# A change to a kernel

A Trainium2 kernel in Tile. Each change is traced through the code before it is run; then its result is given, and at the end why.

## The inputs

From the reference program:

~~~python
D_MODEL = 1024
BATCH = 1
SEQ = 256
DEPTH = 2
MEM_LEN = 256
RMS_EPS = 1e-6
ROPE_THETA = 500000.0
ROPE_FRACTION = 4
Q_BLOCK = 128
MOBA_HEADS = 6
MOBA_DIM = 64
MOBA_BLOCK = 256
MOBA_TOPK = 3
MOBA_Q_BLOCK = 64
DIFF_HEADS = 4
DIFF_QK_DIM = 32
DIFF_V_DIM = 64
SB_HEADS = 6
SB_DIM = 64
XATTN_HEADS = 4
XATTN_DIM = 128
MOBA_W = MOBA_HEADS * MOBA_DIM
DIFF_QK_W = DIFF_HEADS * 2 * DIFF_QK_DIM
DIFF_W = DIFF_HEADS * DIFF_V_DIM
SB_W = SB_HEADS * SB_DIM
D_MIX = MOBA_W + DIFF_W + SB_W
IN_SPLIT_SIZES = (MOBA_W, MOBA_W, MOBA_W, MOBA_W,
                  DIFF_QK_W, DIFF_QK_W, DIFF_W, DIFF_W,
                  SB_W, SB_W, SB_W, SB_W)
D_IN = 4 * MOBA_W + 2 * DIFF_QK_W + 2 * DIFF_W + 4 * SB_W
XATTN_W = XATTN_HEADS * XATTN_DIM
kernel_name = "hybrid_moba_diff_stickbreak_memxattn"
_drawn_inputs = setup_inputs
def setup_inputs(seed: int = 0) -> dict:
    key = jax.random.key(seed)
    ks = jax.random.split(key, 20)
    f32 = jnp.float32
    def w(k, shape, fan_in):
        return jax.random.normal(k, shape, f32) * (fan_in ** -0.5)
    def gain(k, shape):
        return 1.0 + 0.02 * jax.random.normal(k, shape, f32)
    offsets = jax.random.randint(ks[2], (BATCH, 1), 0, 4096, dtype=jnp.int32)
    positions = offsets + jnp.arange(SEQ, dtype=jnp.int32)[None, :]
    return {
        "x": jax.random.normal(ks[0], (BATCH, SEQ, D_MODEL), f32),
        "mem": jax.random.normal(ks[1], (BATCH, MEM_LEN, D_MODEL), f32),
        "positions": positions,
        "attn_norm_g": gain(ks[3], (DEPTH, D_MODEL)),
        "w_in": w(ks[4], (DEPTH, D_MODEL, D_IN), D_MODEL),
        "w_out": w(ks[5], (DEPTH, D_MIX, D_MODEL), D_MIX),
        "diff_lambda_q1": 0.1 * jax.random.normal(ks[6], (DEPTH, DIFF_QK_DIM), f32),
        "diff_lambda_k1": 0.1 * jax.random.normal(ks[7], (DEPTH, DIFF_QK_DIM), f32),
        "diff_lambda_q2": 0.1 * jax.random.normal(ks[8], (DEPTH, DIFF_QK_DIM), f32),
        "diff_lambda_k2": 0.1 * jax.random.normal(ks[9], (DEPTH, DIFF_QK_DIM), f32),
        "diff_head_norm_g": gain(ks[10], (DEPTH, DIFF_V_DIM)),
        "xattn_norm_g": gain(ks[11], (DEPTH, D_MODEL)),
        "mem_norm_g": gain(ks[12], (DEPTH, D_MODEL)),
        "w_xq": w(ks[13], (DEPTH, D_MODEL, XATTN_W), D_MODEL),
        "w_xkv": w(ks[14], (DEPTH, D_MODEL, 2 * XATTN_W), D_MODEL),
        "w_xo": w(ks[15], (DEPTH, XATTN_W, D_MODEL), XATTN_W),
        "final_norm_g": gain(ks[16], (D_MODEL,)),
    }
def setup_inputs(seed=0):
    import zlib
    import numpy as np
    out = dict(_drawn_inputs(seed))
    spreads = {}
    factors = {'attn_norm_g': 3.625,
     'diff_lambda_q1': 8.0,
     'diff_lambda_k1': 3.314,
     'diff_lambda_k2': 4.37,
     'diff_head_norm_g': 7.868,
     'xattn_norm_g': 8.0,
     'mem_norm_g': 8.0,
     'final_norm_g': 2.857}
    for name, (base, spread) in spreads.items():
        noise = np.random.default_rng([zlib.crc32(name.encode()), seed]).standard_normal(out[name].shape)
        drawn = base * np.exp(spread * noise) if base else spread * noise
        out[name] = __import__('jax').numpy.asarray(drawn.astype(out[name].dtype))
    for name, factor in factors.items():
        out[name] = (out[name] * factor).astype(out[name].dtype)
    return out
~~~

## The kernel

This version passes the check below.

~~~python
import math
from contextlib import ExitStack, nullcontext
import numpy as np
import concourse.bass as bass
import concourse.tile as tile
from concourse import mybir
from concourse._compat import with_exitstack
from concourse.masks import make_identity
F32 = mybir.dt.float32
R = mybir.dt.float32r
I32 = mybir.dt.int32
AF = mybir.ActivationFunctionType
OP = mybir.AluOpType
AX = mybir.AxisListType
PS = bass.MemoryType.PSUM
DEPTH = 2
KT = 8
NEG = -1.0e30
EPS = 1e-6
INV = [1.0, 0.193922758102417, 0.03760603070259094, 0.00729266507551074,
       0.001414213445968926, 0.00027424818836152554, 5.3182957344688475e-05, 1.0313385246263351e-05,
       1.0, 0.03760603070259094, 0.001414213445968926, 5.3182957344688475e-05]
_C = dict(mq=0, mk=384, mv=768, mg=1152, dq=1536, dk=1792, dv=2048, dg=2304,
          sq=2560, sk=2944, sv=3328, sg=3712)
def _r(name, a, b):
    return list(range(_C[name] + a, _C[name] + b))
IN_GROUPS = {
    "W0": _r("sq", 0, 384) + _r("sk", 0, 128),
    "M": _r("sk", 128, 384) + _r("sv", 128, 384),
    "T3": _r("mv", 0, 384) + _r("sv", 0, 128),
    "T0": _r("dq", 0, 256) + _r("dk", 0, 256),
    "T1": _r("mq", 0, 384) + _r("mk", 0, 128),
    "T2": _r("mk", 128, 384) + _r("dv", 0, 256),
    "W2": _r("sg", 0, 384) + _r("dg", 0, 128),
    "W3": _r("dg", 128, 256) + _r("mg", 0, 384),
}
OUT_ORDER = [5, 6, 7, 3, 4, 0, 1, 2]
GATE_CHUNK = {"W2": [5, 6, 7, 3], "W3": [4, 0, 1, 2]}
LAYER = [(g, i) for g in ("W2", "W3", "W0", "M", "T0", "T3", "T2", "T1", "K") for i in range(4)]
LAYER += [("O0", 0), ("O0", 1), ("O1", 0), ("O1", 1), ("O0", 2), ("O1", 2), ("O0", 3), ("O1", 3)]
LAYER += [(g, i) for g in ("XQ", "V") for i in range(4)] + [(g, i) for i in range(2) for g in ("XO0", "XO1")]
ORDER = [(l, g, i) for l in range(DEPTH) for g, i in LAYER]
N_GRAN = {"O0": 4, "O1": 4, "XQ": 4, "K": 4, "V": 4, "XO0": 2, "XO1": 2}
N_GRAN.update({g: 4 for g in IN_GROUPS})
JOB_SHARE = 900.0
SB_WAIT, SB_PACE = 8000, 9000
DIFF_WAIT, DIFF_PACE, COMBINE_WAIT = 5000, 5000, 2500
MOBA_WAIT, MOBA_PACE, MOBA_NEXT = 4000, 6000, 700
XO_AHEAD = 4
X_WAIT, PT_WAIT, ROPE_WAIT = 4500, 1500, 5500
NORM_WAIT, FIRST_NORM, DN_AFTER = 12500, 17000, 6000
GAINS = dict(attn=0, xattn=16, mem=32)
LOOKAHEAD = 5
WARM = 18
PT_LAST = 2200
MIX_NORM = 14000
RSTD_WAIT = 2900, 2900
class Trunk:
    def __init__(self, ctx, tc, xT, memT, pos, gains, gfin, lam, hng, w, out):
        self.tc, self.nc = tc, tc.nc
        self.xT, self.memT, self.pos, self.gains_d, self.gfin_d, self.lam_d, self.hng_d, self.w, self.out = (
            xT, memT, pos, gains, gfin, lam, hng, w, out)
        P = lambda name, bufs=1, **k: ctx.enter_context(tc.tile_pool(name=name, bufs=bufs, **k))
        self.const = P("const")
        self.res = P("res")
        self.act = P("act")
        self.wp = P("wp")
        self.work = P("work", 2)
        self.ps = P("ps", 8, space=PS)
        self.now, self.jobs = 0.0, []
        self.stream = ORDER
        self.loaded = {}
        self.n_loaded = 0
    def bank(self):
        return self.ps.tile([128, 512], F32, name="bank")
    def job(self, gen, after=0.0):
        j = [self.now + after, gen]
        self.jobs.append(j)
        return j
    def _step(self, j):
        try:
            pe, wait = next(j[1])
            self.now += pe
            j[0] = self.now + wait
        except StopIteration:
            self.jobs.remove(j)
    def tick(self, ns):
        self.now += ns
        done = 0.0
        for j in list(self.jobs):
            if j[0] <= self.now and done < JOB_SHARE:
                t = self.now
                self._step(j)
                done += self.now - t
    def finish(self, *js):
        for j in js:
            while j in self.jobs:
                first = min((x for x in js if x in self.jobs), key=lambda x: x[0])
                self._step(first)
    def urgent(self):
        return self.tc.high_priority(offset=400)
    def tables(self, name):
        self.tc.keep_in_program_order(self.nc.scalar.preload_act_table_set(name))
    def load_next(self, parts=1, after=None):
        nc = self.nc
        key = self.stream[self.n_loaded]
        raw = self.wp.tile([128, 1024], F32, name="wraw", bufs=5)
        hi = self.wp.tile([128, 1024], R, name="whi", bufs=6)
        lo = self.wp.tile([128, 1024], R, name="wlo", bufs=6)
        n = 1024 // parts
        for i in range(parts):
            c = slice(i * n, i * n + n)
            nc.sync.dma_start(raw[:, c], self.w[self.n_loaded][:, c])
            if after:
                after.pop(0)()
            with self.urgent() if parts > 1 else nullcontext():
                nc.scalar.activation(hi[:, c], raw[:, c], AF.Copy)
                nc.vector.tensor_tensor(lo[:, c], raw[:, c], hi[:, c].bitcast(F32), OP.subtract)
        self.loaded[key] = (hi, lo)
        self.n_loaded += 1
    def gran(self, l, g, i):
        at = self.stream.index((l, g, i))
        while self.n_loaded < min(at + 1 + LOOKAHEAD, len(self.stream)):
            self.load_next()
        hi, lo = self.loaded[l, g, i]
        return hi.rearrange("p (k n) -> p k n", k=2), lo.rearrange("p (k n) -> p k n", k=2)
    def split(self, src, hi, lo):
        self.nc.scalar.activation(hi, src, AF.Copy)
        self.nc.vector.tensor_tensor(lo, src, hi.bitcast(F32), OP.subtract)
    def constants(self):
        nc, C = self.nc, self.const
        self.ident = C.tile([128, 128], F32, name="ident")
        make_identity(nc, self.ident)
        self.identR = C.tile([128, 128], R, name="identR")
        nc.gpsimd.tensor_copy(self.identR, self.ident)
        self.ones = C.tile([128, 1], F32, name="ones")
        nc.vector.memset(self.ones, 1.0)
        tmp = C.tile([128, 256], F32, name="ctmp")
        self.cmask = C.tile([128, 384], F32, name="cmask")
        nc.gpsimd.memset(self.cmask, 0.0)
        for c in (0, 256):
            nc.gpsimd.affine_select(self.cmask[:, c:c + 128], self.cmask[:, c:c + 128], [[-1, 128]],
                                    OP.is_ge, NEG, base=0, channel_multiplier=1)
        nc.gpsimd.memset(tmp, 0.0)
        for c in (0, 128):
            nc.gpsimd.affine_select(tmp[:, c:c + 128], tmp[:, c:c + 128], [[1, 128]],
                                    OP.is_gt, NEG, base=0, channel_multiplier=-1)
        self.smask = C.tile([128, 256], R, name="smask")
        nc.gpsimd.tensor_copy(self.smask, tmp)
        tri = C.tile([128, 128], F32, name="trif")
        nc.gpsimd.memset(tri, -1.0)
        self.allm = C.tile([128, 128], R, name="allm")
        nc.gpsimd.tensor_copy(self.allm, tri)
        nc.gpsimd.affine_select(tri, tri, [[-1, 128]], OP.is_ge, 0.0, base=0, channel_multiplier=1)
        self.trim = C.tile([128, 128], R, name="trim")
        nc.gpsimd.tensor_copy(self.trim, tri)
        self.halves = C.tile([128, 2], F32, name="halves")
        nc.gpsimd.memset(self.halves, 0.0)
        nc.gpsimd.memset(self.halves[0:64, 0:1], 1.0)
        nc.gpsimd.memset(self.halves[64:128, 1:2], 1.0)
        self.hng = C.tile([128, 2], F32, name="hng")
        nc.sync.dma_start(self.hng, self.hng_d)
        posi = C.tile([128, 2], I32, name="posi")
        nc.sync.dma_start(posi, self.pos)
        self.rope_tables(posi)
    def lambdas(self):
        nc, C = self.nc, self.const
        lam = C.tile([128, 8, 32], F32, name="lamv")
        nc.sync.dma_start(lam, bass.AP(tensor=self.lam_d.tensor, offset=self.lam_d.offset,
                                         ap=[[0, 128], [1, 256]]))
        dots = C.tile([128, 4], F32, name="dots")
        scr = C.tile([128, 32], F32, name="lscr")
        for i in range(4):
            nc.vector.tensor_tensor_reduce(scr, lam[:, 2 * i], lam[:, 2 * i + 1], 1.0, 0.0, OP.mult, OP.add,
                                           accum_out=dots[:, i:i + 1])
        nc.scalar.activation(dots, dots, AF.Exp)
        self.lam = C.tile([128, 2], F32, name="lam")
        self.hg = C.tile([128, 2], F32, name="hg")
        for l in range(DEPTH):
            li = 0.8 - 0.6 * math.exp(-0.3 * l)
            nc.vector.tensor_tensor(self.lam[:, l:l + 1], dots[:, 2 * l:2 * l + 1], dots[:, 2 * l + 1:2 * l + 2],
                                    OP.subtract)
            nc.vector.tensor_scalar(self.lam[:, l:l + 1], self.lam[:, l:l + 1], li, None, OP.add)
            nc.vector.tensor_scalar(self.hg[:, l:l + 1], self.hng[:, l:l + 1], 1.0 - li, None, OP.mult)
    def rope_tables(self, posi):
        nc, C = self.nc, self.const
        V = nc.gpsimd
        sh = [128, 2, 12]
        t = lambda n, dt=F32: C.tile(sh, dt, name=n)
        inv, a, k, p = t("inv"), t("ang"), t("ak"), t("ap")
        for j, v in enumerate(INV):
            nc.gpsimd.memset(inv[:, :, j:j + 1], v)
        posf = C.tile([128, 2], F32, name="posf")
        V.tensor_copy(posf, posi)
        V.tensor_tensor(a, inv, posf[:, :, None].to_broadcast(sh), OP.mult)
        magic = 1.5 * 2.0 ** 23
        inv2pi = 1.0 / (2.0 * math.pi)
        parts, rest = [], 2.0 * math.pi
        for s in (9, 21, 33):
            c = math.floor(rest * 2.0 ** s) / 2.0 ** s
            parts.append(c)
            rest -= c
        parts.append(float(np.float32(rest)))
        kh, kl = t("akh", R), t("akl")
        V.tensor_scalar(k, a, inv2pi, None, OP.mult)
        V.tensor_copy(kh, k)
        V.tensor_tensor(kl, k, kh.bitcast(F32), OP.subtract)
        kf = t("akf")
        for q in (kh, kl):
            V.tensor_scalar(kf, q.bitcast(F32), magic, None, OP.add)
            V.tensor_scalar(kf, kf, magic, None, OP.subtract)
            if q is kh:
                V.tensor_copy(kh, kf)
            else:
                V.tensor_copy(kl, kf)
        khf = kh.bitcast(F32)
        for c in parts:
            for q in (khf, kl):
                V.tensor_scalar(p, q, c, None, OP.mult)
                V.tensor_tensor(a, a, p, OP.subtract)
        V.tensor_scalar(k, a, inv2pi, None, OP.mult)
        V.tensor_scalar(k, k, magic, None, OP.add)
        V.tensor_scalar(k, k, magic, None, OP.subtract)
        for c in parts:
            V.tensor_scalar(p, k, c, None, OP.mult)
            V.tensor_tensor(a, a, p, OP.subtract)
        hf, z, sn, cs = t("hf"), t("hz"), t("sn"), t("cs")
        V.tensor_scalar(hf, a, 0.5, None, OP.mult)
        V.tensor_tensor(z, hf, hf, OP.mult)
        for o, first in ((sn, 15), (cs, 16)):
            n = first
            f = lambda n: (-1.0) ** (n // 2) / math.factorial(n)
            V.tensor_scalar(o, z, f(n), None, OP.mult)
            while n > 3:
                n -= 2
                V.tensor_scalar(o, o, f(n), None, OP.add)
                V.tensor_tensor(o, o, z, OP.mult)
        V.tensor_scalar(sn, sn, 1.0, None, OP.add)
        V.tensor_tensor(sn, sn, hf, OP.mult)
        V.tensor_scalar(cs, cs, 1.0, None, OP.add)
        V.tensor_tensor(cs, cs, sn, OP.mult)
        V.tensor_tensor(sn, sn, sn, OP.mult)
        self.sin, self.cos = t("sinr"), t("cosr")
        V.tensor_scalar(self.sin, cs, 2.0, None, OP.mult)
        V.tensor_scalar(self.cos, sn, -2.0, 1.0, OP.mult, OP.add)
    def x_split(self, src, gcol, tagn, add=None, later=False):
        nc = self.nc
        hi, lo = [], []
        sq = self.work.tile([128, 256], F32, name="sqacc", bufs=1)
        with self.urgent():
            for k in range(KT):
                if add:
                    nc.vector.tensor_tensor(src[k], add[k], src[k], OP.add)
                g = self.gains[:, gcol + k:gcol + k + 1]
                h = self.act.tile([128, 256], R, name=f"{tagn}h{k}")
                lw = self.act.tile([128, 256], R, name=f"{tagn}l{k}")
                nc.scalar.activation(h, src[k], AF.Copy, scale=g)
                nc.vector.scalar_tensor_tensor(lw, src[k], g, h.bitcast(F32), OP.mult, OP.subtract)
                hi.append(h)
                lo.append(lw)
        def squares():
            for k in range(KT):
                if k == 0:
                    nc.scalar.activation(sq, src[k], AF.Square)
                else:
                    s = self.work.tile([128, 256], F32, name="sq")
                    nc.scalar.activation(s, src[k], AF.Square)
                    nc.vector.tensor_tensor(sq, sq, s, OP.add)
        if later:
            return hi, lo, sq, squares
        squares()
        return hi, lo, sq
    def inv_root(self, src, mul, add, n, name):
        nc = self.nc
        W = lambda k: self.work.tile([128, n], F32, name=k + name)
        ms, y, t = W("ms"), W("rs"), W("rt")
        if mul == 1.0:
            nc.vector.tensor_scalar(ms, src, add, None, OP.add)
        else:
            nc.vector.tensor_scalar(ms, src, mul, add, OP.mult, OP.add)
        nc.scalar.activation(y, ms, AF.Ln)
        nc.scalar.activation(y, y, AF.Exp, scale=-0.5)
        if n == 1:
            nc.vector.scalar_tensor_tensor(t, y, ms, y, OP.mult, OP.mult)
        else:
            nc.vector.tensor_tensor(t, y, y, OP.mult)
            nc.vector.tensor_tensor(t, t, ms, OP.mult)
        nc.vector.tensor_scalar(t, t, -0.5, 1.5, OP.mult, OP.add)
        nc.vector.tensor_tensor(y, y, t, OP.mult)
        return y
    def rstd(self, sq, r, name="x", wait=1600):
        nc = self.nc
        ps = self.bank()
        for t in range(2):
            nc.tensor.matmul(ps[:, t:t + 1], sq[:, t * 128:(t + 1) * 128], self.ones, start=True, stop=True)
        with self.urgent():
            y = r["col"] = self.inv_root(ps[:, 0:2], 1.0 / 1024, EPS, 2, name)
        yield 350, wait
        pb = self.bank()
        for t in range(2):
            nc.tensor.transpose(pb[:, t * 128:(t + 1) * 128], y[:, t:t + 1].to_broadcast([128, 128]), self.ident)
        bc = r["bc"] = self.work.tile([128, 256], F32, name="rbc" + name, bufs=1)
        with self.urgent():
            nc.vector.tensor_copy(bc, pb[:, 0:256])
        yield 220, 0
    def chunks4(self):
        banks = [self.bank() for _ in range(2)]
        return [banks[m // 2][:, (m % 2) * 256:(m % 2) * 256 + 256] for m in range(4)]
    def w_stationary(self, l, g, xs, staged=None, outs=None, ks=None, ended=None, sep=False):
        nc = self.nc
        xh, xl = xs
        n = 2 * N_GRAN[g]
        outs = outs or self.chunks4()
        ks = ks or range(n)
        if staged is None:
            staged = n
        order = [(k, m) for k in ks if k < staged for m in range(4)]
        order += [(k, m) for m in range(4) for k in ks if k >= staged]
        w = {}
        for i, (k, m) in enumerate(order):
            if k // 2 not in w:
                w[k // 2] = self.gran(l, g, k // 2)
            whi, wlo = w[k // 2]
            kk, c = k % 2, slice(m * 128, m * 128 + 128)
            kw = dict(skip_group_check=True)
            nc.tensor.matmul(outs[m], whi[:, kk, c], xh[k], start=k == 0 and (m % 2 == 0 or sep), stop=False, **kw)
            nc.tensor.matmul(outs[m], whi[:, kk, c], xl[k], start=False, stop=False, **kw)
            nc.tensor.matmul(outs[m], wlo[:, kk, c], xh[k], start=False, stop=k == n - 1, **kw)
            if k == n - 1 and ended:
                ended(m)
            if i % 4 == 3:
                self.tick(1310)
        return outs
    def t_stationary(self, l, g, xs):
        nc = self.nc
        xh, xl = xs
        outs = [self.bank() for _ in range(2)]
        for i in range(4):
            whi, wlo = self.gran(l, g, i)
            for kk in range(2):
                k = 2 * i + kk
                first, last = (k == 0), (k == 7)
                for t in range(2):
                    c = slice(t * 128, t * 128 + 128)
                    nc.tensor.matmul(outs[t], xh[k][:, c], whi[:, kk, :], start=first, stop=False)
                    nc.tensor.matmul(outs[t], xh[k][:, c], wlo[:, kk, :], start=False, stop=False)
                    nc.tensor.matmul(outs[t], xl[k][:, c], whi[:, kk, :], start=False, stop=last)
                self.tick(1310)
        return outs
    def mixed(self, l, g, xs):
        nc = self.nc
        xh, xl = xs
        a, b = self.bank(), self.bank()
        for i in range(4):
            whi, wlo = self.gran(l, g, i)
            for kk in range(2):
                k = 2 * i + kk
                first, last = (k == 0), (k == 7)
                kw = dict(skip_group_check=True)
                for m in range(2):
                    c = slice(m * 128, m * 128 + 128)
                    o = a[:, m * 256:m * 256 + 256]
                    nc.tensor.matmul(o, whi[:, kk, c], xh[k], start=first and m == 0, stop=False, **kw)
                    nc.tensor.matmul(o, whi[:, kk, c], xl[k], start=False, stop=False, **kw)
                    nc.tensor.matmul(o, wlo[:, kk, c], xh[k], start=False, stop=last, **kw)
                for t in range(2):
                    c = slice(t * 128, t * 128 + 128)
                    o = b[:, t * 256:t * 256 + 256]
                    nc.tensor.matmul(o, xh[k][:, c], whi[:, kk, 256:512], start=first and t == 0, stop=False, **kw)
                    nc.tensor.matmul(o, xh[k][:, c], wlo[:, kk, 256:512], start=False, stop=False, **kw)
                    nc.tensor.matmul(o, xl[k][:, c], whi[:, kk, 256:512], start=False, stop=last, **kw)
                self.tick(1310)
        return a, b
    def memory_split(self, l):
        nc = self.nc
        mem = []
        for j in range(2):
            raw = self.wp.tile([128, 4, 256], F32, name="wraw", bufs=5)
            nc.sync.dma_start(raw, self.memT[:, 4 * j:4 * j + 4, :])
            mem += [raw[:, i, :] for i in range(4)]
        mh, ml, sq = self.x_split(mem, GAINS["mem"] + 8 * l, "m")
        self.mem, self.mr = (mh, ml), {}
        self.mjob = self.job(self.rstd(sq, self.mr, "m", 6000), 28000)
    def memory_k(self, l):
        self.xk = self.act.tile([128, 4, 256], F32, name="xkT", bufs=1)
        outs = self.w_stationary(l, "K", self.mem)
        self.finish(self.mjob)
        for m in range(4):
            self.nc.vector.tensor_tensor(self.xk[:, m, :], outs[m], self.mr["bc"], OP.mult)
    def memory_v(self, l, t):
        nc = self.nc
        if t == 0:
            self.xv = self.act.tile([128, 2, 512], F32, name="xv", bufs=1)
        out = self.bank()
        mh, ml = self.mem
        c = slice(t * 128, t * 128 + 128)
        for k in range(8):
            whi, wlo = self.gran(l, "V", k // 2)
            nc.tensor.matmul(out, mh[k][:, c], whi[:, k % 2, :], start=k == 0, stop=False)
            nc.tensor.matmul(out, mh[k][:, c], wlo[:, k % 2, :], start=False, stop=False)
            nc.tensor.matmul(out, ml[k][:, c], whi[:, k % 2, :], start=False, stop=k == 7)
            self.tick(650)
        r = self.mr["col"][:, t:t + 1]
        with self.urgent():
            nc.scalar.activation(self.xv[:, t, 0:256], out[:, 0:256], AF.Copy, scale=r)
            nc.vector.tensor_scalar(self.xv[:, t, 256:512], out[:, 256:512], r, None, OP.mult)
    def rope(self, x, heads, d, r2, at):
        nc = self.nc
        xv = x.rearrange("p t (h d) -> p t h d", d=d)
        sh = [128, 2, heads, r2]
        x1, x2 = xv[:, :, :, 0:r2], xv[:, :, :, r2:2 * r2]
        c = self.cos[:, :, None, at:at + r2].to_broadcast(sh)
        s = self.sin[:, :, None, at:at + r2].to_broadcast(sh)
        T = lambda n: self.work.tile([128, 2, heads, r2], F32, name=n, tag=f"{n}", bufs=1)
        t1, t2, t3, t4 = T("rp1"), T("rp2"), T("rp3"), T("rp4")
        V = nc.vector
        V.tensor_tensor(t1, x1, c, OP.mult)
        V.tensor_tensor(t2, x2, s, OP.mult)
        V.tensor_tensor(t3, x2, c, OP.mult)
        V.tensor_tensor(t4, x1, s, OP.mult)
        V.tensor_tensor(x1, t1, t2, OP.subtract)
        V.tensor_tensor(x2, t3, t4, OP.add)
    def score_banks(self, qa, ka, qb, kb):
        a, b = self.bank(), self.bank()
        near = lambda ps, q, k: self.nc.tensor.matmul(ps[:, 0:128], q[:, 0:128], k[:, 0:128], start=True, stop=True)
        far = lambda ps, q, k: self.nc.tensor.matmul(ps[:, 128:384], q[:, 128:256], k, start=True, stop=True)
        near(a, qa, ka)
        far(b, qb, kb)
        far(a, qa, ka)
        near(b, qb, kb)
        return a, b
    def numerators(self, ps, scale):
        nc = self.nc
        s = self.work.tile([128, 512], F32, name="prob", bufs=4)
        m = self.work.tile([128, 2], F32, name="mx", bufs=4)
        for t, c in ((0, slice(0, 128)), (1, slice(128, 384))):
            nc.vector.tensor_tensor_reduce(s[:, c], ps[:, c], self.cmask[:, c], 1.0, -3.0e38, OP.add, OP.max,
                                           accum_out=m[:, t:t + 1])
        nc.vector.tensor_scalar(m, m, -scale, None, OP.mult)
        sm = self.work.tile([128, 2], F32, name="sum", bufs=4)
        for t, c in ((0, slice(0, 128)), (1, slice(128, 384))):
            nc.scalar.activation(s[:, c], s[:, c], AF.Exp, bias=m[:, t:t + 1], scale=scale,
                                 accum_out=sm[:, t:t + 1])
        nc.vector.reciprocal(sm, sm)
        return s, sm
    def p_transposed(self, p):
        nc = self.nc
        ps = self.bank()
        for b in range(3):
            nc.tensor.transpose(ps[:, b * 128:b * 128 + 128], p[:, b * 128:b * 128 + 128], self.ident)
        pt = self.work.tile([128, 512], F32, name="pt", bufs=4)
        nc.scalar.activation(pt[:, 0:384], ps[:, 0:384], AF.Copy)
        return pt
    def pv(self, v, pts):
        nc = self.nc
        o = self.bank()
        for j in range(2):
            nc.tensor.matmul(o[64 * j:64 * j + 64, 0:256], v(j, 0), pts[j][:, 0:256], start=True, stop=False)
        for j in range(2):
            nc.tensor.matmul(o[64 * j:64 * j + 64, 128:256], v(j, 1), pts[j][:, 256:384], start=False, stop=True)
        return o[:, 0:256]
    def split_merged(self, c):
        i = OUT_ORDER.index(c)
        h = self.act.tile([128, 256], R, name=f"xh{i}")
        lw = self.act.tile([128, 256], R, name=f"xl{i}")
        self.split(self.gate[c], h, lw)
        return h, lw
    def stick_banks(self, qa, ka, qb, kb):
        nc = self.nc
        a, b = self.bank(), self.bank()
        kw = dict(skip_group_check=True)
        near = lambda ps, q, k, s: nc.tensor.matmul(ps[:, 0:256], k[:, 0:128], q, start=s, stop=False, **kw)
        far = lambda ps, q, k, s: nc.tensor.matmul(ps[:, 256:384], k[:, 128:256], q[:, 128:256], start=s, stop=False,
                                                   **kw)
        far(a, qa, ka, True)
        near(b, qb, kb, True)
        near(a, qa, ka, False)
        far(b, qb, kb, False)
        for ps in (a, b):
            diagonal = ps.rearrange("p (b c) -> p b c", c=256)[:, :, 0:128]
            nc.tensor.matmul(diagonal, self.identR, self.smask, start=False, stop=True, **kw)
        return a, b
    def softplus(self, ps):
        nc = self.nc
        z = ps[:, 0:384]
        W = lambda n, dt=F32: self.work.tile([128, 384], dt, name=n)
        e, y, r, hi, lo = W("sbe"), W("sby"), W("sbr"), W("sbh", R), W("sbl", R)
        nc.scalar.activation(e, z, AF.Abs)
        nc.scalar.activation(e, e, AF.Exp, scale=-1.0)
        nc.scalar.activation(y, e, AF.Ln, bias=1.0)
        nc.scalar.activation(r, y, AF.Exp, scale=-1.0)
        nc.vector.scalar_tensor_tensor(r, e, 1.0, r, OP.add, OP.mult)
        nc.vector.scalar_tensor_tensor(r, r, -1.0, y, OP.add, OP.add)
        nc.vector.scalar_tensor_tensor(e, z, 0.0, r, OP.max, OP.add)
        self.split(e, hi, lo)
        return ps, hi, lo
    def stick_weights(self, ps, hi, lo):
        nc = self.nc
        kw = dict(skip_group_check=True)
        z = ps[:, 0:384]
        for p in (hi, lo):
            nc.tensor.matmul(z, self.trim, p, start=False, stop=False, **kw)
            nc.tensor.matmul(ps[:, 128:256], self.allm, p[:, 256:384], start=False, stop=p is lo, **kw)
        w = self.work.tile([128, 512], F32, name="pt", bufs=4)
        nc.scalar.activation(w[:, 0:384], z, AF.Exp)
        return w
    def mixer(self, l):
        nc = self.nc
        xh, xl, sq, squares = self.x_split(self.h, GAINS["attn"] + 8 * l, "x", self.add, True)
        if l:
            squares()
        xs, nr = (xh, xl), {}
        A = lambda shape, n, bufs=1: self.act.tile(shape, F32, name=n, bufs=bufs)
        self.gate = {}
        def gates(g, outs):
            for m, c in enumerate(GATE_CHUNK[g]):
                self.gate[c] = A([128, 256], f"gate{c}")
                nc.vector.tensor_tensor(self.gate[c], outs[m], nr["bc"], OP.mult)
                nc.scalar.activation(self.gate[c], self.gate[c], AF.Silu)
        def norm():
            yield from self.rstd(sq, nr, wait=RSTD_WAIT[l])
            self.tables("silu_and_others")
            yield 0, max(0.0, t2 - self.now)
            gates("W2", o2)
        njob = self.job(norm(), MIX_NORM if l else FIRST_NORM)
        t2 = self.now + 10500
        o2 = self.chunks4()
        self.w_stationary(l, "W2", xs, outs=o2)
        if l == 0:
            squares()
        o3 = self.chunks4()
        self.w_stationary(l, "W3", xs, outs=o3)
        self.finish(njob)
        gates("W3", o3)
        col, bc = nr["col"], nr["bc"]
        self.tables("natural_log_exp_and_others")
        self.memory_split(l)
        sqk = [A([128, 256], f"sqk{i}") for i in range(6)]
        outs = self.w_stationary(l, "W0", xs)
        if l == 0:
            self.lambdas()
        for m in range(4):
            if m < 3:
                nc.vector.scalar_tensor_tensor(sqk[m], outs[m], 0.125, bc, OP.mult, OP.mult)
            else:
                nc.vector.tensor_tensor(sqk[m], outs[m], bc, OP.mult)
        a, b = self.mixed(l, "M", xs)
        for m in range(2):
            nc.vector.tensor_tensor(sqk[4 + m], a[:, m * 256:m * 256 + 256], bc, OP.mult)
        sv = A([128, 2, 256], "sv")
        for t in range(2):
            nc.scalar.activation(sv[:, t, :], b[:, t * 256:t * 256 + 256], AF.Copy, scale=col[:, t:t + 1])
        def token(g, name):
            outs = self.t_stationary(l, g, xs)
            r = A([128, 2, 512], name)
            for t in range(2):
                nc.scalar.activation(r[:, t, :], outs[t], AF.Copy, scale=col[:, t:t + 1])
            return r
        tok = {}
        def sb_v(h, t):
            if h < 2:
                return tok["t3"][:, t, 384 + 64 * h:448 + 64 * h]
            return sv[:, t, 64 * h - 128:64 * h - 64]
        def sb(c):
            qk = [x[64 * j:64 * j + 64] for j in range(2) for x in (sqk[c], sqk[3 + c])]
            z = [self.softplus(ps) for ps in self.stick_banks(*qk)]
            yield 1070, SB_WAIT
            w = [self.stick_weights(*x) for x in z]
            yield 1070, PT_WAIT
            o = self.pv(lambda j, t: sb_v(2 * c + j, t), w)
            nc.vector.tensor_tensor(self.gate[5 + c], o, self.gate[5 + c], OP.mult)
            yield 720, 0
        jobs = [self.job(sb(c), 1500 + SB_PACE * i) for i, c in enumerate((1, 2, 0))]
        def transposed(x, blocks, dst):
            for j in range(0, len(blocks), 2):
                ps = self.bank()
                for b in range(2):
                    for t in range(2):
                        nc.tensor.transpose(ps[:, b * 256 + t * 128:b * 256 + t * 128 + 128],
                                            x[:, t, blocks[j + b] * 128:blocks[j + b] * 128 + 128], self.ident)
                nc.scalar.activation(dst[j // 2], ps, AF.Copy)
                yield 440, 0
        t0 = token("T0", "tq")
        self.rope(t0, 16, 32, 4, 8)
        dT = [A([128, 512], f"dT{i}") for i in range(2)]
        pm = self.work.tile([128, 8], F32, name="dsum")
        tj = self.job(transposed(t0, [0, 1, 2, 3], dT), ROPE_WAIT)
        def diff(h, before):
            self.finish(tj)
            qk = []
            for i in range(2):
                s = 2 * h + i
                cb, r = s // 4, 32 * (s % 4)
                qk += [x[r:r + 32, cb * 256:cb * 256 + 256] for x in dT]
            (p1, r1), (p2, r2) = [self.numerators(ps, 32 ** -0.5) for ps in self.score_banks(*qk)]
            yield 760, DIFF_WAIT
            nc.vector.tensor_scalar(r2, r2, self.lam[:, l:l + 1], None, OP.mult)
            for t, cc in ((0, slice(0, 128)), (1, slice(128, 384))):
                nc.vector.tensor_scalar(p2[:, cc], p2[:, cc], r2[:, t:t + 1], None, OP.mult)
                nc.vector.scalar_tensor_tensor(p1[:, cc], p1[:, cc], r1[:, t:t + 1], p2[:, cc],
                                               OP.mult, OP.subtract)
            yield 0, COMBINE_WAIT
            dpt[h] = self.p_transposed(p1)
            yield 330, PT_WAIT
            if h % 2 == 0:
                return
            self.finish(before)
            c = h // 2
            o = self.pv(lambda j, t: tok["t2"][:, t, 256 + 64 * (2 * c + j):320 + 64 * (2 * c + j)],
                        [dpt[2 * c], dpt[2 * c + 1]])
            q2 = self.work.tile([128, 256], F32, name="sq")
            nc.scalar.activation(q2, o, AF.Square)
            g = self.gate[3 + c]
            nc.vector.scalar_tensor_tensor(g, o, self.hg[:, l:l + 1], g, OP.mult, OP.mult)
            yield 720, 2000
            sums = self.bank()
            for t in range(2):
                nc.tensor.matmul(sums[:, 2 * t:2 * t + 2], q2[:, t * 128:t * 128 + 128], self.halves,
                                 start=True, stop=True)
            nc.vector.tensor_copy(pm[:, 4 * c:4 * c + 4], sums[:, 0:4])
            yield 350, 0
        def diff_norm():
            self.finish(*dj[:4])
            y = self.inv_root(pm, 1.0 / 64, EPS, 8, "d")
            yb = self.work.tile([128, 512], F32, name="prob", bufs=4)
            nc.vector.tensor_copy(yb.rearrange("p (i d) -> p i d", d=64), y[:, :, None].to_broadcast([128, 8, 64]))
            yield 0, 4000
            pb = self.bank()
            for i in range(4):
                nc.tensor.transpose(pb[:, i * 128:i * 128 + 128], yb[:, i * 128:i * 128 + 128], self.ident)
            for c in range(2):
                g = self.gate[3 + c]
                nc.vector.tensor_tensor(g, pb[:, c * 256:c * 256 + 256], g, OP.mult)
            yield 440, 0
        tok["t3"] = token("T3", "t3")
        dpt, dj = {}, []
        for h in range(4):
            dj.append(self.job(diff(h, dj[-1] if h else None), 1000 + DIFF_PACE * h))
        t2 = tok["t2"] = token("T2", "t2")
        self.rope(t2[:, :, 0:256], 4, 64, 8, 0)
        t1 = token("T1", "tq")
        self.rope(t1, 8, 64, 8, 0)
        mT = [A([128, 512], f"mT{i}") for i in range(3)]
        tj2 = self.job(transposed(t1, [0, 1, 2, 3], mT[0:2]), ROPE_WAIT)
        tj3 = self.job(transposed(t2, [0, 1], mT[2:3]), ROPE_WAIT)
        blk = lambda i: mT[i // 2][:, (i % 2) * 256:(i % 2) * 256 + 256]
        def moba(c):
            self.finish(tj2, tj3)
            qk = [x[64 * j:64 * j + 64] for j in range(2) for x in (blk(c), blk(3 + c))]
            ps = []
            for b in self.score_banks(*qk):
                p, r = self.numerators(b, 0.125)
                for t, cc in ((0, slice(0, 128)), (1, slice(128, 384))):
                    nc.vector.tensor_scalar(p[:, cc], p[:, cc], r[:, t:t + 1], None, OP.mult)
                ps.append(p)
            yield 760, MOBA_WAIT
            pts = []
            for j in range(2):
                pts.append(self.p_transposed(ps[j]))
                yield 330, (PT_LAST if j else MOBA_NEXT)
            o = self.pv(lambda j, t: tok["t3"][:, t, 64 * (2 * c + j):64 * (2 * c + j) + 64], pts)
            nc.vector.tensor_tensor(self.gate[c], o, self.gate[c], OP.mult)
            yield 640, 0
        mj = [self.job(moba(c), 8500 + MOBA_PACE * c) for c in range(3)]
        dj.append(self.job(diff_norm(), DN_AFTER))
        self.memory_k(l)
        self.finish(*jobs)
        ms = [self.split_merged(c) for c in OUT_ORDER[:3]]
        outs = [self.chunks4() for _ in range(2)]
        xs = [m[0] for m in ms], [m[1] for m in ms]
        def out_part(n, ks, staged):
            self.w_stationary(l, f"O{n}", xs, outs=outs[n], ks=ks, staged=staged)
        def more(cs):
            for c in cs:
                a, b = self.split_merged(c)
                xs[0].append(a)
                xs[1].append(b)
        out_part(0, range(0, 3), None)
        out_part(1, range(0, 3), None)
        self.finish(*dj)
        more(OUT_ORDER[3:5])
        out_part(0, range(3, 5), None)
        out_part(1, range(3, 5), None)
        self.finish(*mj)
        more(OUT_ORDER[5:])
        out_part(0, range(5, 8), 6)
        out_part(1, range(5, 8), 6)
        self.add = outs[0] + outs[1]
    def cross(self, l):
        nc = self.nc
        xh, xl, sq = self.x_split(self.h, GAINS["xattn"] + 8 * l, "x", self.add)
        nr = {}
        njob = self.job(self.rstd(sq, nr), NORM_WAIT)
        scale = 128 ** -0.5
        oh, ol, have_v = {}, {}, []
        def head(h, outs):
            q = self.work.tile([128, 256], F32, name="xq")
            with self.urgent():
                nc.vector.tensor_tensor(q, outs[h], nr["bc"], OP.mult)
            yield 0, 900 + 400 * h
            ps = self.bank()
            for t in range(2):
                nc.tensor.matmul(ps[:, t * 256:t * 256 + 256], q[:, t * 128:t * 128 + 128], self.xk[:, h, :],
                                 start=True, stop=True)
            mx = self.work.tile([128, 2], F32, name="mx", bufs=4)
            p = self.work.tile([128, 512], F32, name="prob", bufs=4)
            sm = self.work.tile([128, 2], F32, name="sum", bufs=4)
            with self.urgent():
                nc.vector.tensor_reduce(mx, ps.rearrange("p (t k) -> p t k", t=2), AX.X, OP.max)
                nc.vector.tensor_scalar(mx, mx, -scale, None, OP.mult)
                for t in range(2):
                    c = slice(t * 256, t * 256 + 256)
                    nc.scalar.activation(p[:, c], ps[:, c], AF.Exp, bias=mx[:, t:t + 1], scale=scale,
                                         accum_out=sm[:, t:t + 1])
                nc.vector.reciprocal(sm, sm)
                for t in range(2):
                    c = slice(t * 256, t * 256 + 256)
                    nc.vector.tensor_scalar(p[:, c], p[:, c], sm[:, t:t + 1], None, OP.mult)
            yield 860, X_WAIT
            pp = self.bank()
            for t in range(2):
                for k in range(2):
                    nc.tensor.transpose(pp[:, k * 256 + t * 128:k * 256 + t * 128 + 128],
                                        p[:, t * 256 + k * 128:t * 256 + k * 128 + 128], self.ident)
            pt = self.work.tile([128, 512], F32, name="pt", bufs=4)
            with self.urgent():
                nc.scalar.activation(pt, pp, AF.Copy)
            yield 440, PT_WAIT
            while not have_v:
                yield 0, 500
            po = self.bank()
            for k in range(2):
                nc.tensor.matmul(po[:, 0:256], self.xv[:, k, h * 128:h * 128 + 128], pt[:, k * 256:k * 256 + 256],
                                 start=k == 0, stop=k == 1)
            oh[h] = self.act.tile([128, 256], R, name=f"xh{h}")
            ol[h] = self.act.tile([128, 256], R, name=f"xl{h}")
            with self.urgent():
                self.split(po[:, 0:256], oh[h], ol[h])
            yield 860, 0
        outs = self.chunks4()
        self.w_stationary(l, "XQ", (xh, xl), outs=outs)
        self.memory_v(l, 0)
        self.finish(njob)
        hj = [self.job(head(h, outs)) for h in range(4)]
        for j in hj:
            self._step(j)
        self.memory_v(l, 1)
        have_v.append(True)
        if l == DEPTH - 1:
            return self.last_products(l, hj, oh, ol)
        outs = [self.chunks4() for _ in range(2)]
        for h in range(4):
            self.finish(*hj[:min(4, h + XO_AHEAD)])
            for n in range(2):
                self.w_stationary(l, f"XO{n}", (oh, ol), outs=outs[n], ks=[h])
        self.add = outs[0] + outs[1]
    def last_products(self, l, hj, oh, ol):
        nc = self.nc
        out = [[self.bank() for _ in range(2)] for _ in range(2)]
        gain = self.wp.tile([128, 1024], F32, name="wraw", bufs=5)
        nc.sync.dma_start(gain, bass.AP(tensor=self.gfin_d.tensor, offset=self.gfin_d.offset, ap=[[0, 128], [1, 1024]]))
        y = [self.wp.tile([128, 1024], F32, name="wraw", bufs=5) for _ in range(2)]
        ss = self.work.tile([128, 4], F32, name="ssq", bufs=1)
        for t in range(2):
            for n in range(2):
                for k in range(4):
                    nc.tensor.matmul(out[t][n][:, k * 128:k * 128 + 128],
                                     self.h[4 * n + k][:, t * 128:t * 128 + 128], self.ident,
                                     start=k == 0, stop=False, skip_group_check=True)
                self.tick(860)
        self.finish(*hj)
        for t in range(2):
            r = slice(t * 128, t * 128 + 128)
            for n in range(2):
                c = slice(n * 512, n * 512 + 512)
                for h in range(4):
                    whi, wlo = self.gran(l, f"XO{n}", h // 2)
                    kw = dict(start=False, skip_group_check=True)
                    nc.tensor.matmul(out[t][n], oh[h][:, r], whi[:, h % 2, :], stop=False, **kw)
                    nc.tensor.matmul(out[t][n], oh[h][:, r], wlo[:, h % 2, :], stop=False, **kw)
                    nc.tensor.matmul(out[t][n], ol[h][:, r], whi[:, h % 2, :], stop=h == 3, **kw)
                with self.urgent():
                    s = self.work.tile([128, 512], F32, name="prob", bufs=4)
                    nc.scalar.activation(s, out[t][n], AF.Square, scale=1.0 / 32, accum_out=ss[:, 2 * t + n:2 * t + n + 1])
                    nc.vector.tensor_tensor(y[t][:, c], out[t][n], gain[:, c], OP.mult)
                    if n == 0:
                        nc.vector.tensor_scalar(ss[:, 2 * t:2 * t + 1], ss[:, 2 * t:2 * t + 1], EPS, None, OP.add)
            with self.urgent():
                q = self.inv_root(ss[:, 2 * t + 1:2 * t + 2], 1.0, ss[:, 2 * t:2 * t + 1], 1, f"f{t}")
                nc.scalar.activation(y[t][:, 0:512], y[t][:, 0:512], AF.Copy, scale=q)
                nc.vector.tensor_scalar(y[t][:, 512:1024], y[t][:, 512:1024], q, None, OP.mult)
            for c in (slice(512, 1024), slice(0, 512)):
                nc.sync.dma_start(self.out[t, :, c], y[t][:, c])
    def run(self):
        nc = self.nc
        nc.scalar.preload_act_table_set("natural_log_exp_and_others")
        warm = self.const.tile([128, 256], R, name="warm")
        nc.vector.memset(warm.bitcast(F32), 0.0)
        h = self.res.tile([128, KT, 256], F32, name="h")
        self.gains = self.const.tile([128, 48], F32, name="gains")
        nc.sync.dma_start(self.gains, self.gains_d)
        x = lambda a, b: lambda: nc.sync.dma_start(h[:, a:b, :], self.xT[:, a:b, :])
        none = lambda: None
        x(0, 1)()
        self.load_next(2, [x(1, 2), x(2, 4)])
        self.load_next(2, [none, x(4, 6)])
        self.load_next(2, [none, x(6, 8)])
        self.load_next(2)
        self.h = [h[:, k, :] for k in range(KT)]
        self.constants()
        with self.tc.manual_schedule(engines={mybir.EngineType.PE}):
            idle = self.bank()
            for i in range(WARM):
                nc.tensor.matmul(idle[:, 0:256], warm[:, 0:128], warm, start=True, stop=True)
            self.body(h)
    def body(self, h):
        nc = self.nc
        self.add = None
        for l in range(DEPTH):
            self.mixer(l)
            self.cross(l)
@with_exitstack
def trunk_kernel(ctx: ExitStack, tc: tile.TileContext, *args):
    Trunk(ctx, tc, *args).run()
def _layout(inp):
    f = lambda n: np.asarray(inp[n])
    tr = lambda a: np.ascontiguousarray(a.T.reshape(KT, 128, 256).transpose(1, 0, 2))
    d = {"xT": tr(f("x")[0]), "memT": tr(f("mem")[0]),
         "pos": np.ascontiguousarray(f("positions")[0].reshape(2, 128).T)}
    cols = []
    for n in ("attn_norm_g", "xattn_norm_g", "mem_norm_g"):
        cols += [f(n)[l].reshape(KT, 128).T for l in range(DEPTH)]
    d["gains"] = np.ascontiguousarray(np.concatenate(cols, axis=1))
    d["gfin"] = f("final_norm_g").reshape(1, 1024)
    d["lam"] = np.ascontiguousarray(np.stack(
        [f("diff_lambda_" + n)[l] for l in range(DEPTH) for n in ("q1", "k1", "q2", "k2")]))
    g = f("diff_head_norm_g")
    d["hng"] = np.ascontiguousarray(np.concatenate([g, g], axis=1).T)
    def tiles(m, rows=None):
        k = m.shape[0] // 128
        m = m.reshape(k, 128, -1)
        if rows is not None:
            m = m[rows]
        return m.reshape(k // 2, 2, 128, -1).transpose(0, 2, 1, 3).reshape(k // 2, 128, 1024)
    t = {}
    for l in range(DEPTH):
        w = f("w_in")[l]
        for g in IN_GROUPS:
            t[l, g] = tiles(w[:, IN_GROUPS[g]])
        wo, wxo, wkv = f("w_out")[l], f("w_xo")[l], f("w_xkv")[l]
        for n in range(2):
            t[l, f"O{n}"] = tiles(wo[:, 512 * n:512 * n + 512], OUT_ORDER)
            t[l, f"XO{n}"] = tiles(wxo[:, 512 * n:512 * n + 512])
        t[l, "XQ"] = tiles(f("w_xq")[l])
        t[l, "K"], t[l, "V"] = tiles(wkv[:, 0:512]), tiles(wkv[:, 512:1024])
    d["w"] = np.stack([t[l, g][i] for l, g, i in ORDER])
    return d
_INS = ["xT", "memT", "pos", "gains", "gfin", "lam", "hng", "w"]
def kernel(**inputs):
    import concourse.bacc as bacc
    from concourse.bass_utils import run_bass_kernel_spmd
    d = _layout(inputs)
    nc = bacc.Bacc("TRN2", target_bir_lowering=False, num_devices=1)
    args = [nc.dram_tensor(f"in_{n}_dram", d[n].shape, mybir.dt.from_np(d[n].dtype), kind="ExternalInput").ap()
            for n in _INS]
    args.append(nc.dram_tensor("out_0_dram", (2, 128, 1024), F32, kind="ExternalOutput").ap())
    with tile.TileContext(nc) as tc:
        trunk_kernel(tc, *args)
    r = run_bass_kernel_spmd(nc, [{f"in_{n}_dram": d[n] for n in _INS}], core_ids=[0])
    return np.asarray(r.results[0]["out_0_dram"]).reshape(1, 256, 1024)
~~~

## The check

Each version is built for the chip and then run in the instruction-level simulator with its race detector on. The run must end, and the outputs must be finite and agree with the reference within bounds. A version can fail by a data race, a semaphore race, a deadlock, NaN or inf, wrong values, a read of memory that it has not written, or a refusal by the build. The simulator fills memory that was never written with NaN and refuses most reads of bytes that still belong to an earlier tile. Tile gives a tile its slot at its first write; tiles of one tag take their slots in the order in which the code first writes them, while other ready work may be reordered; a deadlock over slots is found when the kernel is built.

## Change 1, to the kernel above

~~~diff
--- before.py
+++ after.py
@@ -51,7 +51,7 @@
 NORM_WAIT, FIRST_NORM, DN_AFTER = 12500, 17000, 6000
 GAINS = dict(attn=0, xattn=16, mem=32)
 LOOKAHEAD = 5
-WARM = 18
+WARM = 14
 PT_LAST = 2200
 MIX_NORM = 14000
 RSTD_WAIT = 2900, 2900
@@ -798,11 +798,12 @@
         nc.vector.memset(warm.bitcast(F32), 0.0)
         h = self.res.tile([128, KT, 256], F32, name="h")
         self.gains = self.const.tile([128, 48], F32, name="gains")
-        nc.sync.dma_start(self.gains, self.gains_d)
         x = lambda a, b: lambda: nc.sync.dma_start(h[:, a:b, :], self.xT[:, a:b, :])
         none = lambda: None
-        x(0, 1)()
-        self.load_next(2, [x(1, 2), x(2, 4)])
+        def first():
+            nc.sync.dma_start(self.gains, self.gains_d)
+            x(0, 1)()
+        self.load_next(2, [first, x(1, 2)])
         self.load_next(2, [none, x(4, 6)])
         self.load_next(2, [none, x(6, 8)])
         self.load_next(2)
~~~

### Trace

1. The hunks.
   - `WARM = 14` shortens the loop of warm-up matmuls into `idle[:, 0:256]`, one PSUM bank under tag `bank`.
   - The standalone gains DMA and the call `x(0, 1)()` go. Both move into a new function `first`, which touches `self.gains` and `h[:, 0:1, :]`.
   - The first `load_next` now gets `[first, x(1, 2)]` in place of `[x(1, 2), x(2, 4)]`. It touches tags `wraw`, `whi`, `wlo` and slices of `h`.

2. Does a shorter warm-up leave anything unset? The loop runs i = 0 to 13, each matmul `start=True, stop=True` into the same 256 columns. `warm` is still zeroed by `nc.vector.memset(warm.bitcast(F32), 0.0)`, and nothing reads `idle`. Its bank still has 14 writes, so its slot is taken at the first and released after the last. The count feeds no semaphore written by hand and no index, so this hunk carries no data.

3. Is `first` callable where it sits? `load_next` runs `after.pop(0)()` with no argument, and `first` takes none. The name `x` that it closes over is bound above it. `self.gains` is allocated before `first` is defined.

4. Run the first load by hand. It has parts = 2, n = 512.
   - i = 0: DMA of raw columns 0:512; the list has two entries, so `first` is popped and issues the gains DMA and the DMA of `h[:, 0:1, :]`. Then the `hi` and `lo` halves are made.
   - i = 1: DMA of raw columns 512:1024; `x(1, 2)` is popped and issues `h[:, 1:2, :]`. The list is now empty.

5. Are the gains now late for their reader? The first read is `g = self.gains[:, gcol + k:gcol + k + 1]` in `x_split`, called from `mixer(0)` inside `self.body(h)`. That is after all four loads in the code, so the DMA is traced before the reader. Tile puts the wait on that write between them; the later issue costs time only.

6. The second load, `[none, x(4, 6)]`: i = 0 pops `none`, which does nothing; i = 1 issues `h[:, 4:6, :]`. The third, `[none, x(6, 8)]`, issues `h[:, 6:8, :]` the same way. The fourth has `after=None`, and issues nothing into `h`.

7. Add up the coverage of `h`, whose shape is [128, 8, 256]. Written k: 0, 1, 4, 5, 6, 7. The old code also had `x(2, 4)`, popped at i = 1 of the first load. The new list drops it, and no other list holds it. So k = 2 and k = 3 receive no DMA: 512 fp32 columns, 2048 bytes per partition.

8. Does something else write those columns before they are read? `self.h = [h[:, k, :] for k in range(KT)]` only makes views. The only other write to them is `nc.vector.tensor_tensor(src[k], add[k], src[k], OP.add)` in `x_split`, under `if add:`. `body` sets `self.add = None` before layer 0, so it is skipped in `mixer(0)`. In `cross(0)` that line would itself read `src[2]` as an input. Nothing in `constants` or `rope_tables` names `h`.

9. Who reads them first? `mixer(0)` calls `x_split(self.h, ..., self.add, True)`. At k = 2 the line `nc.scalar.activation(h, src[k], AF.Copy, scale=g)` reads `h[:, 2, :]`, and the `scalar_tensor_tensor` for `lw` reads it again. Both repeat at k = 3. `res` holds this one tile, so no earlier tile of its pool could have left values there. The bytes are the simulator's NaN fill.

10. Where does it go from there? `xh[2]` and `xl[2]` enter every matmul group of `W2`, so whole banks of sums become NaN. `squares()` puts NaN in `sq` as well, hence in `rstd` and every normalised column. No mask or select stands between, so the output could not be finite if the run went on.

11. Remaining places: the number of `load_next` calls is still four, `wraw` has five slots and `whi`/`wlo` six, and the order of tiles in those tags is unaltered. No new operand, dtype or engine appears, and space does not change.

12. Weighing: the unwritten slices k = 2 and 3 of `h` are certain on every schedule, and are met at the first `x_split` of layer 0. The NaN in sums and output is only the consequence of that read. No ordering or slot fault competes with it. The forecast is a failure by reading memory never written, with NaN as the way it would otherwise show.

Verdict before the run: it reads memory that it has not written, or goes out of bounds (chance of passing: 2 in 100).

### Result

The version read memory that it had not written, or went out of bounds.

~~~text
RuntimeError: Attempt to read data for sbuf tensor h_76 (id: 7) accessed memory that's uninitialized
~~~

## Trying a fix

Steps 7 and 9 found this fault: the message's sbuf tensor `h_76` is the tile `h`, whose slices k = 2 and 3 no DMA writes since `x(2, 4)` left the first list. The repair must supply that load; the idle `none` of the second load comes before `x(4, 6)` and keeps slice order.

~~~diff
--- before.py
+++ after.py
@@ -805,5 +805,5 @@
             x(0, 1)()
         self.load_next(2, [first, x(1, 2)])
-        self.load_next(2, [none, x(4, 6)])
+        self.load_next(2, [x(2, 4), x(4, 6)])
         self.load_next(2, [none, x(6, 8)])
         self.load_next(2)
~~~

The lists now write k = 0, 1, 2 to 3, 4 to 5 and 6 to 7, so all eight slices of `h` are covered once, before `body` is traced. `x(2, 4)` is a lambda without arguments and is popped at i = 0 of the second load; `none` is still used by the third. No tile, slot or space total changes, and Tile orders the reader after the DMA. Little risk remains beyond a fault hidden by the first. Chance of passing: 96 in 100.

The patched version passed the check.

The pass confirms that all eight slices of `h` are now written before they are read; the patched version was not run on a chip. The patch cures the fault with no added wait and keeps both hunks of the change. It gives up only one idle `none`. The `none` of the third load could have held `x(2, 4)` too. `WARM = 14` passed only together with the rest.

## Why change 1 failed

The rule comes from the message: the bytes of a tile must be written before an instruction like this `activation` reads them. Before the change, `x(2, 4)` at i = 1 of the first load protected the read at k = 2 and 3.

On a chip (not run) the code would be harmed too, since a quarter of `x` is never loaded and whatever SBUF held there would enter every projection of `x` and the residual.

The trace in hindsight. Step 7 decided it, by adding up the slices of `h` that the lists still load. Step 8, which excluded another writer through `self.add = None`, and step 9, which found the reader, hold as well. The result bears out that nothing else writes those columns before the read, and the patched version passes with their load restored. The NaN path of step 10 was not run, since the simulator stopped at the read. No second fault showed in the patched version.

To carry over. When a change reorders the loads of one tile among a list of callbacks, write out the slices that every remaining call covers and compare the union with the slices that are read. A new entry in a list of fixed length may have pushed an old one out.
